# A change to a kernel

A Trainium2 kernel in raw Bass. Each change is traced through the code before it is run; then its result is given, and at the end why.

## The inputs

From the reference program:

~~~python
D_MODEL = 1024
BATCH = 1
SEQ = 512
DEPTH = 2
N_A_LAYERS = DEPTH // 2
N_B_LAYERS = DEPTH - N_A_LAYERS
SSM_EXPAND = 2
D_INNER = SSM_EXPAND * D_MODEL
SSM_HEAD_DIM = 64
SSM_HEADS = D_INNER // SSM_HEAD_DIM
SSM_GROUPS = 4
SSM_STATE = 128
CONV_WIDTH = 4
CHUNK = 256
CONV_DIM = D_INNER + 2 * SSM_GROUPS * SSM_STATE
SSM_IN_DIM = D_INNER + CONV_DIM + SSM_HEADS
MLA_HEADS = 16
QK_NOPE = 64
QK_ROPE = 32
V_HEAD = 64
Q_LORA = 384
KV_LORA = 256
ROPE_BASE = 10000.0
Q_BLOCK = 128
MLA_IN_DIM = Q_LORA + MLA_HEADS * V_HEAD
EPS = 1e-6
DEPTH_2 = 1
CHUNK_2 = 128
A_WIDTH = D_MODEL
A_HEADS = 8
A_HEAD_DIM = A_WIDTH // A_HEADS
B_WIDTH = D_MODEL
B_GROUPS = 16
B_GROUP_DIM = B_WIDTH // B_GROUPS
CONV_WIDTH_2 = 3
D_FF = ((8 * D_MODEL // 3 + 127) // 128) * 128
N_IN = 2 * A_WIDTH + 3 * B_WIDTH + 2 * D_MODEL
_drawn_inputs = setup_inputs
def setup_inputs(seed=0):
    out = dict(first_inputs(seed))
    for name, value in second_inputs(seed + 1).items():
        if name != "x":
            out[name + "_2"] = value
    return out
def setup_inputs(seed=0):
    import zlib
    import numpy as np
    out = dict(_drawn_inputs(seed))
    spreads = {}
    factors = {'g_pre': 3.906,
     'ssm_conv_b': 4.161,
     'ssm_g_out': 6.064,
     'kv_g_in': 8.0,
     'kv_g_latent': 8.0,
     'mla_g_q': 8.0,
     'g_final': 82.313,
     'sgu_norm_2': 100.375,
     'sgu_b_2': 92.041,
     'ffn2_norm_2': 20.116,
     'ssm_D': 2.926,
     'ffn1_norm_2': 8.0,
     'mix_norm_2': 3.879,
     'conv_w_2': 3.138,
     'w_proj_b_2': 3.172}
    for name, (base, spread) in spreads.items():
        noise = np.random.default_rng([zlib.crc32(name.encode()), seed]).standard_normal(out[name].shape)
        drawn = base * np.exp(spread * noise) if base else spread * noise
        out[name] = __import__('jax').numpy.asarray(drawn.astype(out[name].dtype))
    for name, factor in factors.items():
        out[name] = (out[name] * factor).astype(out[name].dtype)
    return out
~~~

## The kernel

This version passes the check below. Parts that the changes do not touch are left out, as marked.

~~~python
from contextlib import ExitStack
import numpy as np
import concourse.bass as bass
from concourse import mybir
F32 = mybir.dt.float32
F32R = mybir.dt.float32r
BF16 = mybir.dt.bfloat16
I32 = mybir.dt.int32
ACT = mybir.ActivationFunctionType
ALU = mybir.AluOpType
AX = mybir.AxisListType
D = 1024
S = 512
KT = D // 128
EPS = 1e-6
FT = 22
NR = 4
NS = 3
AHEAD = NS - 1
BIG = -3.0e38
SCALE = 96 ** -0.5
OFF = [0, 512, 896, 1152]
POFF = [0, 128, 384, 768]
TOFF = [0, 512, 1024, 896]
MLA_ORDER = [3, 4, 5, 6, 0, 1, 2, 7, 8, 9, 10]
VECS = [("g_pre0", 8), ("g_pre1", 8), ("conv_w", 96), ("conv_b", 24), ("ssm_D", 16), ("g_out", 16),
# ... lines 27 to 29 left out
def vec_columns():
    at, out = 0, {}
    for name, n in VECS:
        out[name] = (at, n)
        at += n
    return out, at
def conv_units(g):
    return [32 + g, 36 + g] + [16 + 4 * g + j for j in range(4)]
def pair_units():
    z, out = 0, []
    for g in range(4):
        rest = conv_units(g + 1) if g < 3 else []
        for j in range(4):
            mine = []
            for i in range(2):
                if rest and not (i == 1 and j % 2 == 1):
                    mine.append(rest.pop(0))
                else:
                    mine.append(z)
                    z += 1
            out.append(mine)
    return out
# ... lines 52 to 77 left out
def turn_pieces():
    rest, out = 2 * np.pi, []
    for _ in range(4):
        e = np.floor(np.log2(rest))
        c = np.floor(rest / 2.0 ** (e - 7)) * 2.0 ** (e - 7)
        out.append(float(c))
        rest -= c
    return out + [float(np.float32(rest))]
class Sem:
    def __init__(self, handle):
        self.handle = handle
        self.count = 0
class Queue:
    def __init__(self, sem):
        self.sem = sem
        self.steps = []
        self.met = {}
    def wait(self, *marks):
        for m in marks:
            if m is None:
                continue
            if isinstance(m, list):
                self.wait(*m)
                continue
            sem, value = m
            if self.met.get(sem, 0) < value:
                self.met[sem] = value
                self.steps.append(lambda e, s=sem.handle, v=value: e.wait_ge(s, v))
    def run(self, make, *marks, mark=True):
        self.wait(*marks)
        if not mark:
            self.steps.append(make)
            return None
        self.sem.count += 1
        self.steps.append(lambda e, s=self.sem.handle: make(e).then_inc(s, 1))
        return (self.sem, self.sem.count)
    def load(self, out, in_, sem, *marks):
        self.wait(*marks)
        sem.count += 16
        self.steps.append(lambda e: e.dma_start(out, in_).then_inc(sem.handle, 16))
        return (sem, sem.count)
    def now(self):
        return (self.sem, self.sem.count)
def build(nc, dr, out):
    top = ExitStack()
    with top:
        def sem(name):
            return Sem(top.enter_context(nc.semaphore(name)))
        def sb(name, shape, dt=F32, stack=top):
            return stack.enter_context(nc.sbuf_tensor(name, shape, dt))
        P = Queue(sem("s_pe"))
        A = Queue(sem("s_act"))
        V = Queue(sem("s_dve"))
        G = Queue(sem("s_pool"))
        L = Queue(sem("s_sp"))
        def mm(o, l, r, start, stop, *after, mark=False):
            return P.run(lambda e: e.matmul(o, l, r, start=start, stop=stop), *after, mark=mark)
        def flip(o, i, ident, *after, mark=False):
            return P.run(lambda e: e.transpose(o, i, ident), *after, mark=mark)
        def act(o, i, f, *after, **kw):
            return A.run(lambda e: e.activation(o, i, f, **kw), *after)
        def tt(o, a, b, op, *after):
            return V.run(lambda e: e.tensor_tensor(o, a, b, op), *after)
        def ts(o, a, s1, s2, op0, op1, *after):
            if s2 is None:
                return V.run(lambda e: e.tensor_scalar(o, a, s1, None, op0), *after)
            return V.run(lambda e: e.tensor_scalar(o, a, s1, s2, op0, op1), *after)
        def stt(o, a, s, b, op0, op1, *after):
            return V.run(lambda e: e.scalar_tensor_tensor(out=o, in0=a, scalar=s, in1=b, op0=op0, op1=op1), *after)
        def recip(o, a, *after):
            return V.run(lambda e: e.reciprocal(o, a), *after)
        def vcopy(o, a, *after):
            return V.run(lambda e: e.tensor_copy(o, a), *after)
# ... lines 151 to 153 left out
        XR = sb("XR", [128, KT, S], F32R)
        XL = sb("XL", [128, KT, S], F32R)
        H = sb("H", [128, KT, S])
        SQ = [sb(f"SQ{i}", [128, S]) for i in range(2)]
        DG = sb("DG", [128, 4, 128])
        ACC = sb("ACC", [128, S])
        TB = sb("TB", [128, S])
        RS = sb("RS", [128, S])
# ... lines 162 to 167 left out
        SV, SS, RN, RQ, RT, RP = [sb(n, [128, 4]) for n in ("SV", "SS", "RN", "RQ", "RT", "RP")]
        gain2 = sb("gain2", [128, KT])
        PB = [top.enter_context(nc.psum_tensor(f"pb{i}", [128, S], F32)) for i in range(8)]
        s_raw = [sem(f"s_raw{i}") for i in range(NR)]
        s_x = [sem(f"s_x{i}") for i in range(KT)]
        s_vec = sem("s_vec")
        s_misc = [sem(f"s_misc{i}") for i in range(4)]
        s_out = sem("s_out")
        def col(name, i=0):
            at = cols[name][0] + i
            return vec[:, at:at + 1]
# ... lines 179 to 182 left out
        def next_slot():
            todo = hooks[:]
            del hooks[:]
            for step in todo:
                step()
        def stream(i):
            for j in range(len(hi), min(i + AHEAD + 1, len(seq))):
                while asked[0] <= j:
                    fetch(asked[0])
                src = raw[j % NR][:, 0:width(j)]
                r, l = wr[j % NS][:, 0:width(j)], wl[j % NS][:, 0:width(j)]
                free = used[j - NS] if j >= NS else None
                hi.append(act(r, src, ACT.Copy, (s_raw[j % NR], 16 * (j // NR + 1)), free))
                next_slot()
                lo.append(tt(l, src, r.bitcast(F32), ALU.subtract, hi[j]))
            while asked[0] < min(i + AHEAD + 1 + NR, len(seq)):
                fetch(asked[0])
        def width(j):
            return dr[seq[j][0]][seq[j][1]].shape[1]
        def fetch(j):
            name, n = seq[j]
            free = [hi[j - NR], lo[j - NR]] if j >= NR else None
            L.load(raw[j % NR][:, 0:width(j)], dr[name][n], s_raw[j % NR], free)
            asked[0] += 1
        def take(name, n):
            i = len(used)
            assert seq[i] == (name, n), (seq[i], name, n)
            stream(i)
            P.wait(lo[i])
            return wr[i % NS], wl[i % NS]
        def done(mark):
            used.append(mark)
        bank_free = [None] * 8
        class Ring:
            def __init__(self, ids):
                self.ids, self.at = ids, 0
            def next(self):
                b = self.ids[self.at % len(self.ids)]
                self.at += 1
                return b
        def open_bank(b):
            P.wait(bank_free[b])
            return PB[b]
        def three(o, wr_, wl_, xr, xl, first, last, mark=False):
            mm(o, wr_, xr, first, False)
            mm(o, wr_, xl, False, False)
            return mm(o, wl_, xr, False, last, mark=mark)
        later = []
        tile_no = [0]
        def defer(task, tiles=1):
            later.append((tile_no[0] + tiles, task))
        def catch_up(due=None):
            for entry in [t for t in later if due is None or t[0] <= due]:
                if entry in later:
                    later.remove(entry)
                    entry[1]()
        def tile_of(ring, name, n, xr, xl, k=KT, ready=None):
            tile_no[0] += 1
            b = ring.next()
            o = open_bank(b)
            r, l = take(name, n)
            for t in range(k):
                if t == k - 1:
                    catch_up(tile_no[0])
                if ready:
                    P.wait(ready[t])
                c = slice(128 * t, 128 * t + 128)
                m = three(o[:, :], r[:, c], l[:, c], xr[:, t, :], xl[:, t, :], t == 0, t == k - 1, mark=t == k - 1)
            done(m)
            return b, o, m
        def split(r, l, src, gain, *after):
            if gain is None:
                a = act(r, src, ACT.Copy, *after)
                return tt(l, src, r.bitcast(F32), ALU.subtract, a, *after)
            a = act(r, src, ACT.Copy, *after, scale=gain)
            return stt(l, src, gain, r.bitcast(F32), ALU.mult, ALU.subtract, a, *after)
        sq_free = [None, None]
        sq_due = [False, False]
        sq_at, sq_ring = [0], [2]
        def sq_slot():
            i = sq_at[0] % sq_ring[0]
            sq_at[0] += 1
            if sq_due[i]:
                catch_up()
            assert not sq_due[i]
            sq_due[i] = True
            return i
        def token_sums(bank, at, tiles, marks):
            for i in range(4):
                for j, src in enumerate(tiles):
                    m = mm(PB[bank][:, at + i:at + i + 1], src[:, 128 * i:128 * i + 128], ones[:, 0:1], j == 0,
                           j == len(tiles) - 1, marks, mark=i == 3)
            return m
        def square_in(bank, src, j, tiles, *after):
            i = sq_slot()
            a = act(SQ[i][:, :], src, ACT.Square, sq_free[i], *after)
            got = [None]
            def task():
                if j == 0:
                    open_bank(bank)
                got[0] = sq_free[i] = token_sums(bank, 4 * j, [SQ[i]], [a])
                sq_due[i] = False
            defer(task, tiles)
            return got
        class Sums:
            def __init__(self, acc):
                self.acc, self.free, self.mark, self.held = acc, None, None, None
            def add(self, c, src, *after, gain=1.0):
                self.fold()
                if c == 0:
                    self.mark = act(self.acc[:, :], src, ACT.Square, self.free, *after, scale=gain)
                    return
                i = sq_slot()
                self.held = (i, act(SQ[i][:, :], src, ACT.Square, sq_free[i], *after, scale=gain))
            def fold(self):
                if self.held:
                    i, a = self.held
                    m = tt(self.acc[:, :], self.acc[:, :], SQ[i][:, :], ALU.add, a, self.mark)
                    sq_free[i] = self.mark = m
                    sq_due[i] = False
                    self.held = None
            def columns(self, bank, at):
                i, a = self.held
                self.held = None
                m = token_sums(bank, at, [self.acc, SQ[i]], [self.mark, a])
                self.free = sq_free[i] = m
                sq_due[i] = False
                return m
        S1, S2 = Sums(ACC), Sums(TB)
        def root(dst, src, n, *after):
            m = ts(SV[:, :], src, 1.0 / n, EPS, ALU.mult, ALU.add, V.now(), *after)
            m1 = act(SS[:, :], SV[:, :], ACT.Sqrt, m)
            m2 = recip(dst[:, :], SS[:, :], m1)
            m2 = stt(SS[:, :], dst[:, :], 1.0, dst[:, :], ALU.mult, ALU.mult, m2)
            m2 = stt(SS[:, :], SS[:, :], -0.5, SV[:, :], ALU.mult, ALU.mult, m2)
            return m, stt(dst[:, :], SS[:, :], 1.5, dst[:, :], ALU.add, ALU.mult, m2)
        dg = [None, False]
        def spread(bank, r4, mark, use, wait=1):
            if dg[1]:
                catch_up()
            assert not dg[1]
            across = r4[:, :].unsqueeze(2).to_broadcast([128, 4, 128])
            d = tt(DG[:, :, :], ident[:, :].unsqueeze(1).to_broadcast([128, 4, 128]), across, ALU.mult, mark, dg[0])
            dg[1] = True
            def task():
                b = bank() if callable(bank) else bank
                o = open_bank(b)
                dg[0] = mm(o[:, :], ones[:, :], DG[:, :, :].rearrange("p a b -> p (a b)"), True, True, d, mark=True)
                dg[1] = False
                bank_free[b] = use(o, dg[0])
            defer(task, wait)
        def norm_scale(bank, n, mark, r4, use, tiles=1, to=None, wait=1):
            if tiles > 1:
                got = PB[bank][:, 0:4 * tiles].rearrange("p (t i) -> p i t", i=4)
                bank_free[bank] = mark = V.run(lambda e: e.tensor_reduce(RP[:, :], got, AX.X, ALU.add), mark, V.now())
                _, r = root(r4, RP[:, :], n, mark)
            else:
                bank_free[bank], r = root(r4, PB[bank][:, 0:4], n, mark)
            spread(bank if to is None else to, r4, r, use, wait)
            return r
        by_token = [None]
        def residual_norm(tiles=1):
            got = [None]
            def use(o, m):
                got[0] = vcopy(RS[:, :], o[:, :], m, V.now())
                return got[0]
            def task():
                open_bank(3)
                by_token[0] = norm_scale(3, D, S1.columns(3, 0), RN, use)
            defer(task, tiles)
            return got
        ph = ExitStack()
        YN = sb("YN", [128, 16, S], F32, ph)
        SZ = [sb(f"SZ{i}", [128, S], F32, ph) for i in range(2)]
# ... lines 357 to 359 left out
        before = sb("before", [128, 128], F32, ph2)
# ... lines 361 to 373 left out
        for d in (32, 64, 96):
            gt = G.run(lambda e, d=d: e.affine_select(out=before[:, :], in_=before[:, :], compare_op=ALU.not_equal,
                                                      fill=1.0, base=-d, pattern=[[1, 128]], channel_multiplier=-1),
                       g0 if d == 32 else gt)
        G.run(lambda e: e.affine_select(out=mneg[:, :], in_=mneg[:, :], compare_op=ALU.is_ge, fill=BIG,
                                        base=0, pattern=[[-1, 128]], channel_multiplier=1))
# ... lines 380 to 385 left out
        fetch(0)
        xin = [(A if t % 2 == 0 else L).load(H[:, t, :], dr["x"][t], s_x[t]) for t in range(KT)]
        sq_free[0] = act(SQ[0][:, 0:1], ones[:, 0:1], ACT.Square, consts)
        stream(-AHEAD)
        A.wait(vecs)
        V.wait(vecs, consts)
        P.wait(consts)
        U = [sb(f"U{i}", [128, S + 3], F32, ph2) for i in range(2)]
        CV = [sb(f"CV{i}", [128, S], F32, ph2) for i in range(2)]
        XD = sb("XD", [128, 4, 4, 128], F32, ph2)
        BC = sb("BC", [128, 2, S], F32, ph2)
        CB = [sb(f"CB{i}", [128, 1280], F32, ph2) for i in range(2)]
        LL = [sb(f"LL{i}", [128, 2, 1664], F32, ph2) for i in range(2)]
        CH = sb("CH", [64, S], F32R, ph2)
        HQ = sb("HQ", [128, 128], F32R, ph2)
        DT, T1, T2, T3, CM = [sb(n, [128, 128], F32, ph2) for n in ("DT", "T1", "T2", "T3", "CM")]
        DTT = sb("DTT", [128, 4, 32], F32, ph2)
        NCT = sb("NCT", [128, 4, 32], F32, ph2)
        CMT = sb("CMT", [128, 4, 32], F32, ph2)
        negA = sb("negA", [128, 1], F32, ph2)
        prior = sb("prior", [128, 1], F32, ph2)
        pads = [V.run(lambda e, u=u: e.memset(u[:, 0:3], 0.0)) for u in U]
        xsp = [None] * KT
        for t in range(KT):
            xsp[t] = split(XR[:, t, :], XL[:, t, :], H[:, t, :], col("g_pre0", t), xin[t])
        stream(0)
        for t in range(KT):
            S1.add(t, H[:, t, :], xin[t])
        rs = residual_norm(2)
        ring = Ring([0, 1, 4, 5, 6])
        a2 = act(negA[:, :], col("A_log"), ACT.Exp)
        negm = ts(negA[:, :], negA[:, :], -1.0, None, ALU.mult, None, a2)
        first = [tile_of(ring, "ssm_in", 40, XR, XL, ready=xsp)]
        early = conv_units(0)
        while rs[0] is None:
            first.append(tile_of(ring, "ssm_in", early[len(first) - 1], XR, XL))
        assert len(first) <= 5
        b, o, m = first.pop(0)
        for q in range(4):
            r = slice(32 * q, 32 * q + 32)
            c = slice(128 * q, 128 * q + 128)
            mq = tt(DT[r, :], o[r, c], RS[r, c], ALU.mult, m, rs)
        bank_free[b] = mq
        m = ts(DT[:, :], DT[:, :], col("dt_bias"), None, ALU.add, None, mq)
        m = stt(T1[:, :], DT[:, :], -1.0, DT[:, :], ALU.mult, ALU.max, m)
        a = act(T1[:, :], T1[:, :], ACT.Exp, m, scale=-1.0)
        m = ts(T2[:, :], T1[:, :], 2.0, None, ALU.add, None, a)
        m = recip(T3[:, :], T2[:, :], m)
        m = tt(T1[:, :], T1[:, :], T3[:, :], ALU.mult, m)
        m = tt(T2[:, :], T1[:, :], T1[:, :], ALU.mult, m)
        m = ts(T3[:, :], T2[:, :], 1.0 / 17, None, ALU.mult, None, m)
        for k in range(7, 0, -1):
            m = stt(T3[:, :], T3[:, :], 1.0 / (2 * k + 1), T2[:, :], ALU.add, ALU.mult, m)
        m = stt(T3[:, :], T3[:, :], 1.0, T1[:, :], ALU.add, ALU.mult, m)
        m = ts(DT[:, :], DT[:, :], 0.0, None, ALU.max, None, m)
        dtm = stt(DT[:, :], T3[:, :], 2.0, DT[:, :], ALU.mult, ALU.add, m)
        m = ts(T1[:, :], DT[:, :], negA[:, 0:1], None, ALU.mult, None, negm, dtm)
        m = V.run(lambda e: e.memset(T2[:, :], 1.0), m)
        scan = V.run(lambda e: e.tensor_tensor_scan(CM[:, :], T2[:, :], T1[:, :], 0.0, ALU.mult, ALU.add), m)
        dtt, nct, chm = [None], [None], [None]
        def whole_sums():
# ... lines 447 to 449 left out
            bank_free[3] = m
            m = ts(CM[:, :], CM[:, :], prior[:, 0:1], None, ALU.add, None, m)
            a = act(HQ[:, :], CM[:, :], ACT.Copy, m)
            mlo = tt(T1[:, :], CM[:, :], HQ[:, :].bitcast(F32), ALU.subtract, a)
            for q in range(4):
                r = slice(32 * q, 32 * q + 32)
                c = slice(128 * q, 128 * q + 128)
                a = act(CH[0:32, c], HQ[r, :].bitcast(F32), ACT.Copy, a)
                mlo = vcopy(CH[32:64, c], T1[r, :], mlo)
            chm[0] = [a, mlo]
            def by_token():
                o = open_bank(3)
                flip(o[:, 0:128], DT[:, :], ident[:, :], dtm)
                mt = flip(o[:, 128:256], CM[:, :], ident[:, :], m, mark=True)
                dtt[0] = vcopy(DTT[:, :, :].rearrange("p a b -> p (a b)"), o[:, 0:128], mt)
                vcopy(CMT[:, :, :].rearrange("p a b -> p (a b)"), o[:, 128:256], mt)
                nct[0] = ts(NCT[:, :, :].rearrange("p a b -> p (a b)"), o[:, 128:256], -1.0, None, ALU.mult, None, mt)
                bank_free[3] = nct[0]
            defer(by_token)
        defer(whole_sums, 2)
        at_u = [0]
        cv_free = [None, None]
        u_free = [None, None]
        def conv(n, dst, ch, got, *after):
            b, o, m = first.pop(0) if first else tile_of(ring, "ssm_in", n, XR, XL)
            i = at_u[0] % 2
            at_u[0] += 1
            u, c = U[i], CV[i][:, :]
            m = tt(u[:, 3:3 + S], o[:, :], RS[:, :], ALU.mult, m, rs, pads[i], u_free[i])
            bank_free[b] = m
            m = ts(c, u[:, 0:S], col("conv_w", 4 * ch), col("conv_b", ch), ALU.mult, ALU.add, m, cv_free[i])
            for k in range(1, 4):
                m = stt(c, u[:, k:k + S], col("conv_w", 4 * ch + k), c, ALU.mult, ALU.add, m)
            u_free[i] = m
            def gate():
                cv_free[i] = act(dst, c, ACT.Silu, m, *after)
                got.append(cv_free[i])
            hooks.append(gate)
        tring = Ring([2, 7])
        bc_free, cb_free, cbm = None, [None, None], [None] * 4
        bcm = [[], [], [], []]
        xd_free = [None] * 4
        xdm = [[None] * 4 for _ in range(4)]
        xm = [[] for _ in range(16)]
        def mix_matrix(g, blocks):
            nonlocal bc_free
            for k in blocks:
                n = S - 128 * k
                b = tring.next()
                o = open_bank(b)
                bc_free = mm(o[:, 0:n], BC[:, 0, 128 * k:128 * k + 128], BC[:, 1, 128 * k:S], True, True, bcm[g],
                             mark=True)
                cbm[g] = tt(CB[g % 2][:, OFF[k]:OFF[k] + n], o[:, 0:n], tri[:, 0:n], ALU.mult, bc_free, cb_free[g % 2],
                            consts)
                bank_free[b] = cbm[g]
        def to_tokens(g, j):
            if dtt[0] is None:
                defer(lambda: to_tokens(g, j))
                return
            t = 4 * g + j
            b = tring.next()
            o = open_bank(b)
            for i in range(4):
                m = flip(o[:, 128 * i:128 * i + 128], YN[:, t, 128 * i:128 * i + 128], ident[:, :], xm[t], mark=i == 3)
            h = 2 * t
            scale = DTT[:, :, h:h + 2].unsqueeze(3).to_broadcast([128, 4, 2, 64])
            m = tt(XD[:, :, j, :].rearrange("p s (a d) -> p s a d", a=2),
                   o[:, :].rearrange("p (s a d) -> p s a d", s=4, a=2), scale, ALU.mult, m, xd_free[j], dtt)
            bank_free[b] = m
            xdm[g][j] = m
# ... lines 520 to 522 left out
        def unit(n):
            if n < 16:
                b, o, m = tile_of(ring, "ssm_in", n, XR, XL)
                i = n % 2
                assert yev[n] is not None
                m = tt(SZ[i][:, :], o[:, :], RS[:, :], ALU.mult, m, z_free[i])
                bank_free[b] = m
                a = act(SZ[i][:, :], SZ[i][:, :], ACT.Silu, m)
                yn = YN[:, n, :]
                def gate():
                    m = tt(yn, yn, SZ[i][:, :], ALU.mult, a, yev[n])
                    z_free[i] = m
                    st = square_in(3, yn, n % 4, 2, m)
                    if n % 4 == 3:
                        defer(lambda: norm_scale(3, 512, st, RN, use, tiles=4, to=tring.next, wait=2), 2)
                def use(o, m):
                    for t in range(n - 3, n + 1):
                        m = ynm[t] = stt(YN[:, t, :], YN[:, t, :], col("g_out", t), o[:, :], ALU.mult, ALU.mult, m)
                    return m
                hooks.append(gate)
            elif n < 32:
                g, j = (n - 16) // 4, n % 4
                conv(n, YN[:, n - 16, :], n - 16, xm[n - 16])
                defer(lambda: to_tokens(g, j), 2)
            else:
                g, j = n % 4, (n - 32) // 4
                conv(n, BC[:, j, :], n - 16, bcm[g], bc_free)
                if j == 1:
                    defer(lambda: mix_matrix(g, (0, 1)), 2 if g else 3)
                    defer(lambda: mix_matrix(g, (2, 3)), 3 if g else 4)
        for n in early:
            unit(n)
        ll_free = [None] * 2
        ring, cring = Ring([0, 1]), Ring([4, 5])
        units = pair_units()
        am = [None] * 32
        def decays(q):
            assert chm[0] and nct[0]
            P.wait(chm)
            for h in (2 * q, 2 * q + 1):
                w, free = LL[q % 2][:, h % 2, :], ll_free[q % 2]
                b = cring.next()
                o = open_bank(b)
                m = mm(o[:, :], pick[:, h:h + 1].to_broadcast([64, 128]), CH[:, :], True, True, mark=True)
                for k in range(4):
                    m1 = act(w[:, 512 * k:512 * k + 128], o[:, 128 * k:128 * k + 128], ACT.Relu, m, free, nct,
                             bias=CMT[:, k, h:h + 1], scale=-1.0)
                for k in range(3):
                    act(w[:, 512 * k + 128:512 * k + S - 128 * k], o[:, 128 * k + 128:S], ACT.Exp, m, free,
                        bias=NCT[:, k, h:h + 1])
                diag = w[:, 0:128]
                diag = bass.AP(diag.tensor, diag.offset, [diag.ap[0], [512, 4], [1, 128]])
                am[h] = bank_free[b] = act(diag, diag, ACT.Exp, m1, scale=-1.0)
        decays(0)
        for q in range(16):
# ... lines 578 to 586 left out
            for k in range(4):
                n = S - 128 * k
                w = LL[q % 2][:, :, 512 * k:512 * k + n]
                ready = tt(w, w, CB[g % 2][:, OFF[k]:OFF[k] + n].unsqueeze(1).to_broadcast([128, 2, n]), ALU.mult,
                           am[2 * q + 1], cbm[g])
            cb_free[g % 2] = ready
            unit(units[q][0])
            if q < 15:
# ... lines 595 to 598 left out
            for h in (2 * q, 2 * q + 1):
                p = h % 2
                for k in range(4):
                    m = mm(y[64 * p:64 * p + 64, 128 * k:S], XD[:, k, j, 64 * p:64 * p + 64],
                           LL[q % 2][:, p, 512 * k:512 * k + S - 128 * k], k == 0, k == 3, ready, xdm[g][j],
                           mark=k == 3)
            ll_free[q % 2] = m
            xd_free[j] = m
            yev[q] = stt(YN[:, q, :], YN[:, q, :], col("ssm_D", q), y[:, :], ALU.mult, ALU.add, m)
            bank_free[6] = yev[q]
        tring = Ring([2])
        unit(14)
        assert not any(sq_due[2:])
        fence = [P.now(), V.now(), A.now()]
        ph2.close()
        ph2 = ExitStack()
        YR = sb("YR", [128, 16, S], F32R, ph2)
        YL = sb("YL", [128, 16, S], F32R, ph2)
# ... lines 617 to 619 left out
        def ysplit(t):
            ysp[t] = split(YR[:, t, :], YL[:, t, :], YN[:, t, :], None, ynm[t])
        ysplit(0)
        ysplit(1)
        unit(15)
        def after_residual(c, m, gain):
            S1.add(c, H[:, c, :], m)
            return split(XR[:, c, :], XL[:, c, :], H[:, c, :], gain, m) if gain is not None else None
        banks = [4, 5, 6, 7]
        for k in range(8):
# ... lines 630 to 648 left out
        MAGIC = 12582912.0
# ... lines 650 to 675 left out
        ring = Ring([0, 1, 2])
# ... lines 677 to 693 left out
        CQ = sb("CQ", [128, 2, 3, S], F32R, ph)
        CK = sb("CK", [128, 2, 2, S], F32R, ph)
        SG = sb("SG", [128, 8, S], F32, ph)
        VT = sb("VT", [128, 4, 1024], F32, ph)
        QT = [sb(f"QT{i}", [96, S], F32, ph) for i in range(4)]
        KH = [sb(f"KH{i}", [96, S], F32, ph) for i in range(4)]
        PP = [sb(f"PP{i}", [128, 1280], F32, ph) for i in range(3)]
        PT = [sb(f"PT{i}", [128, 1280], F32, ph) for i in range(2)]
        TQ = sb("TQ", [128, S], F32, ph)
        RK = sb("RK", [128, S], F32, ph)
        Q2 = [sb(f"Q2{i}", [96, S], F32, ph) for i in range(2)]
        OT = sb("OT", [128, S], F32, ph)
        st4 = [sb(f"st4{i}", [128, 4, 4], F32, ph) for i in range(3)]
# ... lines 707 to 709 left out
        for k in range(4):
            r, l = take("kv_down", k)
            for t in (2 * k, 2 * k + 1):
                P.wait(xsp[t])
                for n in range(3):
                    if t == 0:
# ... lines 716 to 742 left out
            def use(o, m):
                rk[0] = vcopy(RK[:, :], o[:, :], m)
                return rk[0]
            def latent_norm():
                rt[0] = norm_scale(7, 256, st, RT, use, tiles=2)
# ... lines 748 to 751 left out
        ring = Ring([4, 5, 6, 0, 1])
# ... lines 753 to 764 left out
                def use(o, m):
                    tq[0] = tt(TQ[:, :], o[:, :], TB[:, :], ALU.mult, m, krm)
                    return tq[0]
# ... lines 768 to 783 left out
        ring = Ring([0, 1])
# ... lines 785 to 789 left out
        def project_q(pr, p):
            r, l = half
            h = 2 * pr + p
            b = ring.next()
            o = open_bank(b)
            for t in range(3):
                c = slice(384 * p + 128 * t, 384 * p + 128 * t + 128)
                m = three(o[:, :], r[:, c], l[:, c], CQ[:, 0, t, :], CQ[:, 1, t, :], t == 0, t == 2, mark=t == 2)
            if p == 1:
                done(m)
            qt = QT[h % 4]
            m1 = tt(Q2[p][64:96, :], o[96:128, :], TQ[96:128, :], ALU.mult, m, tq, q2_free[p], krm)
            m2 = tt(qt[:, :], o[0:96, :], TQ[0:96, :], ALU.mult, m, q_free[h % 4])
            bank_free[b] = m2
            qm[h] = tt(qt[64:96, :], qt[64:96, :], Q2[p][64:96, :], ALU.add, m1, m2)
            q2_free[p] = qm[h]
        def project_k(pr):
            r, l = half
            b = ring.next()
            o = open_bank(b)
            for t in range(2):
                c = slice(768 + 128 * t, 896 + 128 * t)
                m = three(o[:, :], r[:, c], l[:, c], CK[:, 0, t, :], CK[:, 1, t, :], t == 0, t == 1, mark=t == 1)
            for p in range(2):
                h = 2 * pr + p
                km[h] = tt(KH[h % 4][0:64, :], o[64 * p:64 * p + 64, :], RK[64 * p:64 * p + 64, :], ALU.mult, m, rk,
                           k_free[h % 4], krm)
            bank_free[b] = km[h]
        def project(pr, p):
            if p == 0:
                half[:] = take("qk", pr)
                project_q(pr, 0)
                project_k(pr)
            else:
                project_q(pr, 1)
        SB = [(3, 384), (4, 0), (3, 0), (2, 0)]
        em, pm = [None] * 16, [None] * 16
        lowest = [None]
        def scores(h):
            q, kh = QT[h % 4], KH[h % 4]
            pp, sm = PP[h % 3], st4[h % 3]
            P.wait(qm[h], km[h])
            sc = [None] * 4
            for i in (3, 2, 0, 1):
                b, at = SB[i]
                if at == 0:
                    open_bank(b)
                n = 128 * (i + 1)
                mm(PB[b][:, at:at + n], q[:, 128 * i:128 * i + 128], kh[:, 0:n], True, False)
                sc[i] = mm(PB[b][:, at + n - 128:at + n], identb[:, :], mneg[:, :], False, True, mark=True)
            q_free[h % 4] = sc[1]
            k_free[h % 4] = sc[1]
            for i in (3, 2, 0, 1):
                b, at = SB[i]
                n = 128 * (i + 1)
                m = V.run(lambda e, i=i, b=b, at=at, n=n: e.tensor_reduce(sm[:, 0, i:i + 1], PB[b][:, at:at + n], AX.X,
                                                                           ALU.max), sc[0] if b == 3 else sc[i],
                          pm[h - 3] if h >= 3 else None)
            lowest[0] = ts(sm[:, 1, :], sm[:, 0, :], -SCALE, None, ALU.mult, None, m, pp_free[h % 3])
        def exponents(h):
            pp, sm = PP[h % 3], st4[h % 3]
            m = lowest[0]
            for i in (3, 2, 0, 1):
                b, at = SB[i]
                n = 128 * (i + 1)
                a = act(pp[:, POFF[i]:POFF[i] + n], PB[b][:, at:at + n], ACT.Exp, m, pp_free[h % 3],
                        bias=sm[:, 1, i:i + 1], scale=SCALE, accum_out=sm[:, 2, i:i + 1])
                if (b, at) != (3, 0):
                    bank_free[b] = a
            em[h] = a
        def weigh(h):
            pp, sm = PP[h % 3], st4[h % 3]
            m = recip(sm[:, 3, :], sm[:, 2, :], em[h])
            for i in range(4):
                c = slice(POFF[i], POFF[i] + 128 * (i + 1))
                pm[h] = ts(pp[:, c], pp[:, c], sm[:, 3, i:i + 1], None, ALU.mult, None, m)
        def turn(h, b, at, k, mark):
            pp = PP[h % 3]
            for i in range(k, 4):
                m = flip(PB[b][:, at + 128 * (i - k):at + 128 * (i - k) + 128],
                         pp[:, POFF[i] + 128 * k:POFF[i] + 128 * k + 128], ident[:, :], mark=mark and i == 3)
            return m
        pte = [None] * 3
        def turned(h, b, c0, c1, m):
            pte[c0 // 512] = bank_free[b] = act(PT[h % 2][:, c0:c1], PB[b][:, 0:c1 - c0], ACT.Copy, m, pt_free[h % 2])
        def turn_most(h):
            P.wait(pm[h])
            open_bank(5)
            turned(h, 5, 0, 512, turn(h, 5, 0, 0, True))
            open_bank(6)
            turn(h, 6, 0, 1, False)
            turned(h, 6, 512, 1024, turn(h, 6, 384, 3, True))
        def turn_rest(h):
            open_bank(5)
            pp_free[h % 3] = turn(h, 5, 0, 2, True)
            turned(h, 5, 1024, 1280, pp_free[h % 3])
        def values(h):
            pt = PT[h % 2]
            e0, e1, e2 = pte
            if h % 2 == 0:
                open_bank(7)
            rows = slice(64 * (h % 2), 64 * (h % 2) + 64)
            for k, e in ((0, e0), (1, e1), (3, e1), (2, e2)):
                n = S - 128 * k
                m = mm(PB[7][rows, 128 * k:S], VT[:, k, 64 * h:64 * h + 64], pt[:, TOFF[k]:TOFF[k] + n], k == 0, k == 2,
                       e, mark=k == 2)
            pt_free[h % 2] = m
            if h % 2 == 1:
                j = h // 2
                m = tt(OT[:, :], PB[7][:, :], SG[:, j, :], ALU.mult, m, sgm, ot_free[0])
                bank_free[7] = m
                ot_free[0] = split(XR[:, j, :], XL[:, j, :], OT[:, :], None, m)
                xsp[j] = ot_free[0]
        project(0, 0)
        project(0, 1)
        for h in range(18):
            if h >= 2:
                turn_most(h - 2)
            if h < 16:
                scores(h)
            if h >= 2:
                turn_rest(h - 2)
            if h < 16:
                exponents(h)
            if 1 <= h <= 16:
                weigh(h - 1)
            if h < 14:
                project(h // 2 + 1, h % 2)
            if h >= 2:
                values(h - 2)
        ring = Ring([0, 1, 2, 4, 5, 6])
        at = cols["g_final"][0], cols["ffn1_norm"][0]
        gm = tt(gain2[:, :], vec[:, at[0]:at[0] + KT], vec[:, at[1]:at[1] + KT], ALU.mult)
        A.wait(gm)
        fin = []
        for n in range(8):
            b, o, m = tile_of(ring, "mla_out", n, XR, XL, ready=xsp)
            m = tt(H[:, n, :], H[:, n, :], o[:, :], ALU.add, m)
            bank_free[b] = m
            S1.add(n, H[:, n, :], m)
            S2.add(n, H[:, n, :], m, gain=col("g_final", n))
            fin.append(m)
        lastm = P.now()
        for n in range(8):
            xsp[n] = split(XR[:, n, :], XL[:, n, :], H[:, n, :], gain2[:, n:n + 1], fin[n], lastm if n == 0 else None)
        ph.close()
        rs = [None]
        def two_norms():
            open_bank(3)
            m = S1.columns(3, 0)
            m = S2.columns(3, 4)
            _, r1 = root(RN, PB[3][:, 0:4], D, m)
            m = tt(RP[:, :], RN[:, :], RN[:, :], ALU.mult, r1)
            m = tt(RP[:, :], RP[:, :], PB[3][:, 4:8], ALU.mult, m)
            bank_free[3] = m
            _, m = root(RQ, RP[:, :], D, m)
            both = tt(RQ[:, :], RQ[:, :], RN[:, :], ALU.mult, m)
            def use_both(o, m):
                rs[0] = vcopy(RS[:, :], o[:, :], m, V.now())
                spread(3, RN, r1, use_first)
                return rs[0]
            def use_first(o, m):
                for n in range(KT):
                    m = stt(H[:, n, :], H[:, n, :], col("g_final", n), o[:, :], ALU.mult, ALU.mult, m, xsp[n])
                return m
            spread(3, RQ, both, use_both)
        defer(two_norms, 2)
        def ffn(name, next_gain, rs):
            ph = ExitStack()
            HR = sb(name + "HR", [128, FT, S], F32R, ph)
            HL = sb(name + "HL", [128, FT, S], F32R, ph)
            GA = [sb(f"{name}GA{i}", [128, S], F32, ph) for i in range(2)]
            UP = [sb(f"{name}UP{i}", [128, S], F32, ph) for i in range(2)]
            fence = [P.now(), V.now(), A.now()]
            ring = Ring([0, 1, 2, 4, 5, 6, 7])
            up_free = [None, None]
            ga_free = [None, None]
# ... lines 967 to 969 left out
            for j in range(2 * FT):
                held.append(tile_of(ring, name + "_in", FT * (j % 2) + j // 2, XR, XL, ready=xsp))
                if j == 0:
                    V.wait(fence)
                    A.wait(fence)
                assert len(held) < 7
                while rs[0] is not None and held:
                    b, o, m = held.pop(0)
                    t, up = len(hsp), a is not None
                    i = t % 2
                    if not up:
                        m = tt(GA[i][:, :], o[:, :], RS[:, :], ALU.mult, m, rs, ga_free[i])
                        bank_free[b] = m
                        a = act(GA[i][:, :], GA[i][:, :], ACT.Silu, m)
                        continue
                    m = tt(UP[i][:, :], o[:, :], RS[:, :], ALU.mult, m, up_free[i])
                    bank_free[b] = m
                    m = tt(UP[i][:, :], UP[i][:, :], GA[i][:, :], ALU.mult, m, a)
                    ga_free[i] = m
                    up_free[i] = split(HR[:, t, :], HL[:, t, :], UP[i][:, :], None, m)
                    hsp.append(up_free[i])
                    a = None
            assert len(hsp) == FT
            for c in range(KT):
                b = ring.next()
                o = open_bank(b)
                for n in range(3):
                    r, l = take(name + "_out", 3 * c + n)
                    for k in range(8 if n < 2 else 6):
                        t = 8 * n + k
                        P.wait(hsp[t])
                        s = slice(128 * k, 128 * k + 128)
                        m = three(o[:, :], r[:, s], l[:, s], HR[:, t, :], HL[:, t, :], t == 0, t == FT - 1, mark=True)
                    done(m)
                m = stt(H[:, c, :], o[:, :], 0.5, H[:, c, :], ALU.mult, ALU.add, m)
                bank_free[b] = m
                xsp[c] = after_residual(c, m, next_gain(c))
# ... lines 1007 to 1010 left out
        YA = sb("YA", [128, 2, 8, S], F32R, ph)
        ph2 = ExitStack()
        VG = sb("VG", [128, 4, 1024], F32, ph2)
        UG = sb("UG", [128, 8, S], F32, ph2)
        BB = sb("BB", [128, 1024], F32, ph2)
        WS = sb("WS", [128, 8, 128], F32, ph2)
# ... lines 1017 to 1022 left out
        ring = Ring([0, 1, 2])
        for hf in range(2):
            banks = [4, 5, 6, 7]
            for k in range(4):
                r, l = take("mix_v", 4 * hf + k)
                for t in (2 * k, 2 * k + 1):
                    c = slice(512 * (t % 2), 512 * (t % 2) + 512)
                    if t == 6:
                        catch_up()
                    P.wait(xsp[t])
                    for i in range(4):
                        if t == 0:
# ... lines 1035 to 1053 left out
        _, m = root(RT, vr[:, :], D, m)
# ... lines 1055 to 1088 left out
        YB = sb("YB", [128, 2, 8, S], F32R, ph)
        MG = sb("MG", [128, 2, 8, S], F32R, ph)
        C1 = TB
        TP = [sb(f"TP{i}", [128, S + 2], F32, ph) for i in range(2)]
        CW = [sb("CW", [128, S], F32, ph), ACC]
# ... lines 1094 to 1098 left out
        ring = Ring([0, 1, 2, 4, 5, 6, 7])
# ... lines 1100 to 1151 left out
        def finish(o, m):
            for n in range(KT):
                r = stt(H[:, n, :], H[:, n, :], col("final_norm", n), o[:, :], ALU.mult, ALU.mult, m)
                stored.append(L.load(out[n], H[:, n, :], s_out, r))
            return r
# ... lines 1157 to 1164 left out
        def _(e):
            for step in L.steps:
                step(e)
        @block.scalar
        def _(e):
            for step in A.steps:
                step(e)
        @block.vector
        def _(e):
            for step in V.steps:
                step(e)
        @block.gpsimd
        def _(e):
            for step in G.steps:
                step(e)
        @block.tensor
        def _(e):
            for step in P.steps:
                step(e)
def lhs_tiles(w, cols):
    k = w.shape[0] // 128
    w = w[:, cols].reshape(k, 128, -1, 128)
    return np.ascontiguousarray(w.transpose(2, 1, 0, 3)).reshape(w.shape[2], 128, k * 128)
def rows_of(w, width):
    k = w.shape[0] // 256
    w = w.reshape(k, 2, 128, w.shape[1] // width, width)
    return np.ascontiguousarray(w.transpose(3, 0, 2, 1, 4)).reshape(-1, 128, 2 * width)
def lay_out(inputs):
# ... lines 1193 to 1195 left out
    dtc = np.tile(np.arange(5120, 5152), 4)
# ... lines 1197 to 1212 left out
    f["mla_out"] = lhs_tiles(z["mla_w_out"][0], np.arange(1024))
# ... lines 1214 to 1226 left out
    def fold(a):
        return a.reshape(-1, 128).T
    freq = np.arange(16, dtype=np.float32) * np.float32(2)
    inv = np.tile(np.float32(10000.0) ** (-freq / np.float32(32)), 8)
    sign = np.tile(np.repeat(np.float32([-1.0, 1.0]), 16), 4)
    parts = {
# ... lines 1233 to 1240 left out
        "dt_bias": np.tile(z["ssm_dt_bias"][0], 4)[:, None], "A_log": np.tile(z["ssm_A_log"][0], 4)[:, None],
# ... lines 1242 to 1245 left out
def program(nc, f):
    dr = {}
    for n, a in f.items():
        dt = I32 if n == "positions" else F32
        dr[n] = nc.dram_tensor("in_" + n, a.shape, dt, kind="ExternalInput").ap()
    out = nc.dram_tensor("out_0", (8, 128, 512), F32, kind="ExternalOutput").ap()
    for n in ("ffn1_out", "ffn2_out"):
        dr[n] = Units(dr[n])
    dr["sgu_b"] = dr["sgu_b"].to_broadcast([128, 1024])
    build(nc, dr, out)
class Units:
    def __init__(self, ap):
        self.ap = ap
    def __getitem__(self, n):
        return self.ap[n // 3][:, 1024 * (n % 3):min(1024 * (n % 3) + 1024, 2816)]
def kernel(**inputs):
    import concourse.bacc as _bacc
    from concourse.bass_utils import run_bass_kernel_spmd as _run
    f = lay_out(inputs)
    nc = _bacc.Bacc("TRN2", target_bir_lowering=False, num_devices=1)
    program(nc, f)
    r = _run(nc, [{"in_" + n: a for n, a in f.items()}], core_ids=[0])
    got = r.results[0]["out_0"]
    return np.ascontiguousarray(got.reshape(1024, 512).T).reshape(1, 512, 1024)
~~~

## The check

Each version is built for the chip and then run in the instruction-level simulator with its race detector on. The run must end, and the outputs must be finite and agree with the reference within bounds. A version can fail by a data race, a semaphore race, a deadlock, NaN or inf, wrong values, a read of memory that it has not written, or a refusal by the build. The simulator fills memory that was never written with NaN and refuses most reads of bytes that still belong to an earlier tile.

## Change 1, to the kernel above

~~~diff
--- before.py
+++ after.py
@@ -236,7 +236,7 @@
                 if entry in later:
                     later.remove(entry)
                     entry[1]()
-        def tile_of(ring, name, n, xr, xl, k=KT, ready=None):
+        def tile_of(ring, name, n, xr, xl, k=KT, ready=None, marks=None):
             tile_no[0] += 1
             b = ring.next()
             o = open_bank(b)
@@ -247,7 +247,10 @@
                 if ready:
                     P.wait(ready[t])
                 c = slice(128 * t, 128 * t + 128)
-                m = three(o[:, :], r[:, c], l[:, c], xr[:, t, :], xl[:, t, :], t == 0, t == k - 1, mark=t == k - 1)
+                m = three(o[:, :], r[:, c], l[:, c], xr[:, t, :], xl[:, t, :], t == 0, t == k - 1,
+                          mark=t == k - 1 or marks is not None)
+                if marks is not None:
+                    marks.append(m)
             done(m)
             return b, o, m
         def split(r, l, src, gain, *after):
@@ -311,11 +314,13 @@
         S1, S2 = Sums(ACC), Sums(TB)
         def root(dst, src, n, *after):
             m = ts(SV[:, :], src, 1.0 / n, EPS, ALU.mult, ALU.add, V.now(), *after)
-            m1 = act(SS[:, :], SV[:, :], ACT.Sqrt, m)
-            m2 = recip(dst[:, :], SS[:, :], m1)
-            m2 = stt(SS[:, :], dst[:, :], 1.0, dst[:, :], ALU.mult, ALU.mult, m2)
-            m2 = stt(SS[:, :], SS[:, :], -0.5, SV[:, :], ALU.mult, ALU.mult, m2)
-            return m, stt(dst[:, :], SS[:, :], 1.5, dst[:, :], ALU.add, ALU.mult, m2)
+            m2 = ts(SS[:, :].bitcast(I32), SV[:, :].bitcast(I32), 1, None, ALU.logical_shift_right, None, m)
+            m2 = ts(dst[:, :].bitcast(I32), SS[:, :].bitcast(I32), -1.0, float(0x5F3759DF), ALU.mult, ALU.add, m2)
+            for _ in range(4):
+                m2 = stt(SS[:, :], dst[:, :], 1.0, dst[:, :], ALU.mult, ALU.mult, m2)
+                m2 = stt(SS[:, :], SS[:, :], -0.5, SV[:, :], ALU.mult, ALU.mult, m2)
+                m2 = stt(dst[:, :], SS[:, :], 1.5, dst[:, :], ALU.add, ALU.mult, m2)
+            return m, m2
         dg = [None, False]
         def spread(bank, r4, mark, use, wait=1):
             if dg[1]:
@@ -412,7 +417,7 @@
         for t in range(KT):
             S1.add(t, H[:, t, :], xin[t])
         rs = residual_norm(2)
-        ring = Ring([0, 1, 4, 5, 6])
+        ring = Ring([0, 1, 4, 5, 6, 7])
         a2 = act(negA[:, :], col("A_log"), ACT.Exp)
         negm = ts(negA[:, :], negA[:, :], -1.0, None, ALU.mult, None, a2)
         first = [tile_of(ring, "ssm_in", 40, XR, XL, ready=xsp)]
@@ -485,7 +490,7 @@
                 cv_free[i] = act(dst, c, ACT.Silu, m, *after)
                 got.append(cv_free[i])
             hooks.append(gate)
-        tring = Ring([2, 7])
+        tring = Ring([2, 3])
         bc_free, cb_free, cbm = None, [None, None], [None] * 4
         bcm = [[], [], [], []]
         xd_free = [None] * 4
@@ -543,17 +548,19 @@
             elif n < 32:
                 g, j = (n - 16) // 4, n % 4
                 conv(n, YN[:, n - 16, :], n - 16, xm[n - 16])
-                defer(lambda: to_tokens(g, j), 2)
+                defer(lambda: to_tokens(g, j), 2 if g else 4)
             else:
                 g, j = n % 4, (n - 32) // 4
                 conv(n, BC[:, j, :], n - 16, bcm[g], bc_free)
                 if j == 1:
-                    defer(lambda: mix_matrix(g, (0, 1)), 2 if g else 3)
-                    defer(lambda: mix_matrix(g, (2, 3)), 3 if g else 4)
+                    wait = 2 if g else 3
+                    defer(lambda: mix_matrix(g, (0, 1)), wait)
+                    defer(lambda: mix_matrix(g, (2,)), wait + 1)
+                    defer(lambda: mix_matrix(g, (3,)), wait + 2)
         for n in early:
             unit(n)
         ll_free = [None] * 2
-        ring, cring = Ring([0, 1]), Ring([4, 5])
+        ring, cring, tring = Ring([0, 1]), Ring([4, 5]), Ring([2, 7])
         units = pair_units()
         am = [None] * 32
         def decays(q):
@@ -857,12 +864,15 @@
                 if (b, at) != (3, 0):
                     bank_free[b] = a
             em[h] = a
+        over = [None]
+        def total(h):
+            over[0] = recip(st4[h % 3][:, 3, :], st4[h % 3][:, 2, :], em[h])
         def weigh(h):
             pp, sm = PP[h % 3], st4[h % 3]
-            m = recip(sm[:, 3, :], sm[:, 2, :], em[h])
+            m = over[0]
             for i in range(4):
                 c = slice(POFF[i], POFF[i] + 128 * (i + 1))
-                pm[h] = ts(pp[:, c], pp[:, c], sm[:, 3, i:i + 1], None, ALU.mult, None, m)
+                pm[h] = act(pp[:, c], pp[:, c], ACT.Copy, m, scale=sm[:, 3, i:i + 1])
         def turn(h, b, at, k, mark):
             pp = PP[h % 3]
             for i in range(k, 4):
@@ -903,16 +913,18 @@
         project(0, 0)
         project(0, 1)
         for h in range(18):
+            if 1 <= h <= 16:
+                total(h - 1)
             if h >= 2:
                 turn_most(h - 2)
             if h < 16:
                 scores(h)
             if h >= 2:
                 turn_rest(h - 2)
+            if 1 <= h <= 16:
+                weigh(h - 1)
             if h < 16:
                 exponents(h)
-            if 1 <= h <= 16:
-                weigh(h - 1)
             if h < 14:
                 project(h // 2 + 1, h % 2)
             if h >= 2:
@@ -923,15 +935,15 @@
         A.wait(gm)
         fin = []
         for n in range(8):
-            b, o, m = tile_of(ring, "mla_out", n, XR, XL, ready=xsp)
+            read = []
+            b, o, m = tile_of(ring, "mla_out", n, XR, XL, ready=xsp, marks=read)
             m = tt(H[:, n, :], H[:, n, :], o[:, :], ALU.add, m)
             bank_free[b] = m
             S1.add(n, H[:, n, :], m)
             S2.add(n, H[:, n, :], m, gain=col("g_final", n))
             fin.append(m)
-        lastm = P.now()
         for n in range(8):
-            xsp[n] = split(XR[:, n, :], XL[:, n, :], H[:, n, :], gain2[:, n:n + 1], fin[n], lastm if n == 0 else None)
+            xsp[n] = split(XR[:, n, :], XL[:, n, :], H[:, n, :], gain2[:, n:n + 1], fin[n], read[n])
         ph.close()
         rs = [None]
         def two_norms():
~~~

### Trace

1. The hunks in order.
 - `tile_of` gains `marks`, an optional mark per k-step.
 - `root` moves from ACT Sqrt plus one refinement to a bit seed and four Newton steps on V, in SV, SS and dst.
 - The early ring becomes [0, 1, 4, 5, 6, 7].
 - `tring` becomes [2, 3] early, then [2, 7].
 - `to_tokens` for g = 0 is deferred 4 tiles. `mix_matrix` runs as (0, 1), (2,), (3,) at wait, wait+1, wait+2.
 - `total(h)` takes the reciprocal; `weigh` moves to ACT, before `exponents`.
 - The XR/XL rewrite waits on `read[n]` instead of `lastm`.

2. Is `marks` sound? Each `three` marks its last matmul, so `read[t]` means step t has read `xr[:, t]` and `xl[:, t]`. Since `read = []` is renewed per n, the list left is that of tile n = 7, with eight entries. Matmuls complete in program order, so `read[n]` also covers the older tiles' reads of slice n. Both the ACT and V instructions of `split` receive it.

3. `root` values: `ts(SS.bitcast(I32), ..., 1, None, logical_shift_right)` shifts raw bits. The next instruction computes `-1.0 * i + 0x5F3759DF` arithmetically. The Trainium skill's VectorE page says integers are computed in fp32, exact only below 2^24. Values near 1.6e9 therefore round by tens of units, a relative seed error near 1e-5, far below the seed's own few percent. Each Newton step is y(1.5 − 0.5·v·y²), in the order SS = y², SS = −0.5·SS·SV, dst = (SS + 1.5)·dst. Four steps reach fp32. SV is at least EPS, hence positive.

4. `root` ordering: the removed ACT read of SV and write of SS leave V as sole user, and every V step waits on the preceding `m2`. Does a lost V-on-ACT wait expose something? For H in `use_first`, V waits `xsp[n]`, whose lo part waited on the later ACT copy. The ACC sum reaches V through P's column mark. Both close.

5. Early banks. Tile numbers must be counted. `residual_norm(2)` is due at 2. Tile 1 is unit 40, bank 0. Tile 2, bank 1, runs the norm task; its `spread` is due at 3. Tile 3, bank 4, sets `rs[0]`. So `first` holds three entries and one is popped for dt. `defer(whole_sums, 2)` is due at 5.

6. Early units are 32, 36, 16, 17, 18, 19. Units 32 and 36 pop `first`, so `tile_no` stays 3. At unit 36, j = 1 and g = 0, so `wait = 3`: the three mix tasks are due at 6, 7 and 8. Unit 16 is tile 4 (bank 5), 17 is tile 5 (bank 6), 18 is tile 6 (bank 7), 19 is tile 7 (bank 0). `to_tokens(0, j)` are due at 8, 9, 10, 11.

7. Bank 3 is shared now. Tile 5 runs `whole_sums` there and defers `by_token` to 6. In tile 6 the list order gives `mix_matrix(0, (0, 1))` first: k = 0 on bank 2, k = 1 on bank 3, through `open_bank(b)`. Then `by_token` calls `open_bank(3)`, waiting for `bank_free[3] = cbm[g]`. Bank 7, last read by unit 18's V multiply, is guarded by `bank_free[7]` when `tring` becomes [2, 7]. No bank collision there.

8. Are all CB pieces ready for the main loop? Tile 7 runs mix (2,). After `for n in early` no tile has number 8 yet, so mix (3,) is still in `later`. `decays(0)` asserts only `chm[0] and nct[0]`, set in tiles 5 and 6, and issues no deferred work.

9. At q = 0, g = 0, the printed loop runs k = 0..3 over `tt(w, w, CB[g % 2][:, OFF[k]:OFF[k] + n]..., cbm[g])`. For k = 3, n = 128 and the read is `CB[0][:, 1152:1280]`. The next tile is made by `unit(units[q][0])`, printed after this loop: unit 33, tile 8. Its `catch_up(8)` emits `mix_matrix(0, (3,))`, which writes columns 1152 to 1279.

10. Might a wait rescue it? `cbm[0]` is not None, but it names the k = 2 mark from tile 7. Also, the k = 3 write is later in V's own queue, so no wait could place it ahead. Before the change (2, 3) was due at 3 + 4 = 7, the last early tile, so it just fitted.

11. Could the omitted lines between `for q in range(16):` and the multiply run deferred work? They are left out and cannot be settled. Everything printed (`unit`, `decays`, `conv`) calls `catch_up` only from a tile, `sq_slot` or `spread`, and none occurs between tile 7 and the read. The last z unit and its squares come later, as they need `yev`.

12. What does the read return? CB is allocated from `ph2` before anything printed is released, and CB[0] columns 1152 on have had no writer. The fill is NaN. LL[0] for k = 3 becomes NaN, and the y matmul for k = 3 adds it into the last 128 tokens of bank 6. `yev[0]` carries it to YN. Because the late write follows the read in V order and also waits on `cb_free`, this is not a race.

13. `to_tokens(0, 0)` at tile 8 does precede the q = 0 y matmuls, so XD is ready. For g = 1, unit 37's tile is 9 or thereabouts and mix (3,) near 13, ahead of q = 4.

14. Attention: `total(h-1)` waits `em[h-1]`. `weigh` on ACT waits `over[0]`, which follows that mark. Reuse of `sm[:, 3, :]` three heads on is closed by `pm[h - 3]` in the max reduces of `scores`. `turn_most(h-2)` waits the ACT `pm` from the previous trip. PP reuse keeps `pp_free`. An ACT Copy with a [128, 1] scale is legal.

15. Weighing: the root seed, bank 3 sharing, ACT weighing and `read[n]` all hold. The premature read of `CB[0][:, 1152:1280]` at q = 0 follows from tile counting and occurs on every schedule, unless an unseen line drains `later`. The operands are in bounds, so the expected symptom is NaN on the way to the output. A report as a never-written read is the nearest alternative.

Verdict before the run: it produces NaN or inf (chance of passing: 24 in 100).

### Result

The version read memory that it had not written, or went out of bounds.

~~~text
RuntimeError: Attempt to read data for sbuf tensor CB0 (id: 49) accessed memory that's uninitialized
~~~

## Trying a fix

Steps 8 to 10 found this. CB0 in the message is CB[0]; the reader is the q = 0 multiply with k = 3 on columns 1152 to 1279. The g = 0 task mix_matrix(g, (3,)) must fall due at tile 7, not 8; groups 1 to 3 have tiles to spare.

~~~diff
--- before.py
+++ after.py
@@ -557,5 +557,5 @@
                     defer(lambda: mix_matrix(g, (0, 1)), wait)
                     defer(lambda: mix_matrix(g, (2,)), wait + 1)
-                    defer(lambda: mix_matrix(g, (3,)), wait + 2)
+                    defer(lambda: mix_matrix(g, (3,)), wait + (2 if g else 1))
         for n in early:
             unit(n)
~~~

Tile 7 now writes both k = 2 and k = 3, on banks 2 and 3, before the first multiply; bank 3 waits for by_token's reads. The final bc_free also exists before unit 33 passes it to the gate that rewrites BC, closing a possible race. Later groups keep their spread. The risk is a fault hidden behind this one, in the attention reordering or the left-out lines; the printed marks there appear complete. Chance of passing: 85 in 100.

The patched version passed the check.

The run confirms that `wait + 1` for group 0 closes the unwritten read; the patched version was not run on a chip. The patch cures it, giving up only group 0's one-tile gap between k = 2 and k = 3. By the tile count, starting all three tasks a tile earlier would keep it; that order was not run. The forecast's "closing a possible race" is false: the `BC` gate already followed tile 8's mark, and so the k = 3 matmul.

## Why change 1 failed

The rule that decides is in the kernel's own `defer` and `catch_up`: a deferred task is issued at a tile that reaches its number, or earlier by a `catch_up()` without a number, as in `sq_slot` and `spread`; every write must be issued before its first reader. No printed line makes such a call between the deferral and the q = 0 multiply once the (3,) task is in `later`. Before the change, `(2, 3)` was due at 3 + 4 = 7, the last early tile, so it just fitted. By the same order a chip would multiply by stale SBUF bytes and damage the last 128 tokens (not run).

The trace in hindsight. The cause was right, but the failure class forecast was not the one reported. Steps 6, 8 and 9 decided it, and their numbers recount correctly.

The false step is 15: "the expected symptom is NaN on the way to the output". Step 12 has the same fault where it lets the read return NaN and follows it through LL[0] and the y matmul into YN: in this check the read returns nothing. The simulator refused it before any NaN travelled on, and step 15 ranked that report only as "the nearest alternative".

Step 11 rested on left-out lines; the result fits its assumption that nothing there drains `later`. The patched version keeps the bit-seeded `root`, bank 3 sharing, ACT weighing and `read[n]`, so those doubts are settled for the simulator only.

To carry over. When deferred work is split into more pieces with later due numbers, count the tiles issued before the first reader and check that the last piece falls due no later than the last of them, unless something else issues it before that reader. Where the check refuses reads of unwritten memory, expect that refusal ahead of the NaN the bytes would spread.
